# Attention phase rescheduled: outputs paired per KV group, score and softmax order changed, layer-norm steps and the last convolution taps moved

A Trainium2 kernel in Tile, reviewed for correctness before it was run.

## The reference

~~~python
import math
import jax, jax.numpy as jnp
from jax import lax
import numpy as np
D_MODEL = 1024
BATCH = 1
SEQ = 256
DEPTH = 1
MEM_LEN = 256
HEAD_DIM = 64
N_HEADS = D_MODEL // HEAD_DIM
N_KV_GROUPS = 4
HEADS_PER_GROUP = N_HEADS // N_KV_GROUPS
CMP_BLOCK = 32
CMP_STRIDE = 16
SEL_BLOCK = 64
SEL_TOP_N = 16
WINDOW = 512
Q_BLOCK = 128
SEL_Q_CHUNK = 16
CONV_CH = D_MODEL
CONV_WIDTH = 31
X_HEADS = 4
X_HEAD_DIM = D_MODEL // X_HEADS
D_FF = int(math.ceil(8 * D_MODEL / 3 / 256)) * 256
REL_BUCKETS = 32
REL_MAX_DIST = 128
EPS = 1e-6
SPLIT_SIZES = (
    2 * CONV_CH,
    N_HEADS * HEAD_DIM,
    N_KV_GROUPS * HEAD_DIM,
    N_KV_GROUPS * HEAD_DIM,
    N_KV_GROUPS * HEAD_DIM,
    N_KV_GROUPS * HEAD_DIM,
    N_KV_GROUPS * HEAD_DIM,
    N_KV_GROUPS * HEAD_DIM,
    3 * N_HEADS,
    D_MODEL,
    D_MODEL,
)
N_IN = sum(SPLIT_SIZES)
SPLIT_POINTS = tuple(int(v) for v in np.cumsum(SPLIT_SIZES)[:-1])
kernel_name = "hybrid_conformer_nsa_block"
def rms_norm(x, g):
    xf = x.astype(jnp.float32)
    y = xf * lax.rsqrt(jnp.mean(xf * xf, axis=-1, keepdims=True) + EPS)
    return (y * g.astype(jnp.float32)).astype(x.dtype)
def layer_norm(x, g, b):
    xf = x.astype(jnp.float32)
    mu = jnp.mean(xf, axis=-1, keepdims=True)
    xc = xf - mu
    y = xc * lax.rsqrt(jnp.mean(xc * xc, axis=-1, keepdims=True) + EPS)
    return (y * g.astype(jnp.float32) + b.astype(jnp.float32)).astype(x.dtype)
def t5_bucket(dist):
    n = jnp.maximum(dist, 0)
    max_exact = REL_BUCKETS // 2
    nf = jnp.maximum(n, 1).astype(jnp.float32)
    large = max_exact + (jnp.log(nf / max_exact) / math.log(REL_MAX_DIST / max_exact)
                         * (REL_BUCKETS - max_exact)).astype(jnp.int32)
    large = jnp.minimum(large, REL_BUCKETS - 1)
    return jnp.where(n < max_exact, n, large)
def masked_softmax(s, mask):
    s = jnp.where(mask, s, -1e30)
    m = jnp.max(s, axis=-1, keepdims=True)
    p = jnp.where(mask, jnp.exp(s - m), 0.0)
    return p / jnp.maximum(jnp.sum(p, axis=-1, keepdims=True), 1e-30)
def conv_module(u, dw_w, dw_b, ln_g, ln_b, pw_w):
    a, gt = jnp.split(u, 2, axis=-1)
    v = a * jax.nn.sigmoid(gt)
    v = lax.conv_general_dilated(
        v, dw_w[:, None, :], window_strides=(1,),
        padding=((CONV_WIDTH - 1, 0),),
        dimension_numbers=("NWC", "WIO", "NWC"),
        feature_group_count=CONV_CH) + dw_b
    v = jax.nn.silu(layer_norm(v, ln_g, ln_b))
    return v @ pw_w
def compress_blocks(blocks, pos, w1, w2):
    z = blocks + pos[None, None, :, None, :]
    z = jnp.einsum("bnlgd,lde->bnge", z, w1)
    return jax.nn.silu(z) @ w2
def nsa_attention(q, kc, vc, ks, vs, kw, vw, gate_logits, cmp_pos, cmp_w1, cmp_w2, rel_bias):
    B, S = q.shape[0], q.shape[1]
    G, R, Dh = N_KV_GROUPS, HEADS_PER_GROUP, HEAD_DIM
    scale = 1.0 / math.sqrt(Dh)
    qg = q.reshape(B, S, G, R, Dh)
    t = jnp.arange(S)
    n_cmp = (S - CMP_BLOCK) // CMP_STRIDE + 1
    cidx = np.arange(n_cmp)[:, None] * CMP_STRIDE + np.arange(CMP_BLOCK)[None, :]
    k_cmp = compress_blocks(kc[:, cidx], cmp_pos[0], cmp_w1[0], cmp_w2[0])
    v_cmp = compress_blocks(vc[:, cidx], cmp_pos[1], cmp_w1[1], cmp_w2[1])
    c_end = jnp.arange(n_cmp) * CMP_STRIDE + CMP_BLOCK - 1
    dist_c = t[:, None] - c_end[None, :]
    bias_c = rel_bias[t5_bucket(dist_c)].reshape(S, n_cmp, G, R).transpose(2, 3, 0, 1)
    s_c = jnp.einsum("bsgrd,bngd->bgrsn", qg, k_cmp).astype(jnp.float32) * scale + bias_c
    p_cmp = masked_softmax(s_c, dist_c >= 0)
    o_cmp = jnp.einsum("bgrsn,bngd->bsgrd", p_cmp.astype(v_cmp.dtype), v_cmp)
    n_sel = S // SEL_BLOCK
    top_n = min(SEL_TOP_N, n_sel)
    jj = np.arange(n_cmp)[:, None] * CMP_STRIDE
    mm0 = np.arange(n_sel)[None, :] * SEL_BLOCK
    overlap = ((jj < mm0 + SEL_BLOCK) & (jj + CMP_BLOCK > mm0)).astype(np.float32)
    imp = jnp.einsum("bgrsn,nm->bsgm", p_cmp, jnp.asarray(overlap))
    blk_t = (t // SEL_BLOCK)[:, None]
    mm = jnp.arange(n_sel)[None, :]
    forced = (mm == 0) | (mm == blk_t) | (mm == blk_t - 1)
    valid = mm <= blk_t
    score = jnp.where(forced[None, :, None, :], jnp.inf,
                      jnp.where(valid[None, :, None, :], imp, -jnp.inf))
    _, sel_idx = lax.top_k(score, top_n)
    ksg = ks.reshape(B, n_sel, SEL_BLOCK, G, Dh).transpose(0, 3, 1, 2, 4)
    vsg = vs.reshape(B, n_sel, SEL_BLOCK, G, Dh).transpose(0, 3, 1, 2, 4)
    bias_g = rel_bias.reshape(REL_BUCKETS, G, R)
    nc = S // SEL_Q_CHUNK
    q_ch = qg.reshape(B, nc, SEL_Q_CHUNK, G, R, Dh).swapaxes(0, 1)
    i_ch = sel_idx.reshape(B, nc, SEL_Q_CHUNK, G, top_n).swapaxes(0, 1)
    starts = jnp.arange(nc) * SEL_Q_CHUNK
    b_ix = jnp.arange(B)[:, None, None, None]
    g_ix = jnp.arange(G)[None, None, :, None]
    n_keys = top_n * SEL_BLOCK
    def sel_chunk(args):
        qc, ic, st = args
        kg = ksg[b_ix, g_ix, ic].reshape(B, SEL_Q_CHUNK, G, n_keys, Dh)
        vg = vsg[b_ix, g_ix, ic].reshape(B, SEL_Q_CHUNK, G, n_keys, Dh)
        kpos = (ic[..., None] * SEL_BLOCK + jnp.arange(SEL_BLOCK)).reshape(B, SEL_Q_CHUNK, G, n_keys)
        tq = st + jnp.arange(SEL_Q_CHUNK)
        dist = tq[None, :, None, None] - kpos
        bias = bias_g[t5_bucket(dist), g_ix]
        s = jnp.einsum("bqgrd,bqgkd->bqgrk", qc, kg).astype(jnp.float32) * scale \
            + bias.swapaxes(-1, -2)
        p = masked_softmax(s, (dist >= 0)[:, :, :, None, :])
        return jnp.einsum("bqgrk,bqgkd->bqgrd", p.astype(vg.dtype), vg)
    o_slc = lax.map(sel_chunk, (q_ch, i_ch, starts)).swapaxes(0, 1).reshape(B, S, G, R, Dh)
    nq = S // Q_BLOCK
    kwp = jnp.pad(kw, ((0, 0), (WINDOW, 0), (0, 0), (0, 0)))
    vwp = jnp.pad(vw, ((0, 0), (WINDOW, 0), (0, 0), (0, 0)))
    q_bl = qg.reshape(B, nq, Q_BLOCK, G, R, Dh).swapaxes(0, 1)
    def win_block(args):
        qb, i = args
        start = i * Q_BLOCK
        kb = lax.dynamic_slice_in_dim(kwp, start, Q_BLOCK + WINDOW, axis=1)
        vb = lax.dynamic_slice_in_dim(vwp, start, Q_BLOCK + WINDOW, axis=1)
        tq = start + jnp.arange(Q_BLOCK)
        kpos = start - WINDOW + jnp.arange(Q_BLOCK + WINDOW)
        dist = tq[:, None] - kpos[None, :]
        mask = (dist >= 0) & (dist < WINDOW) & (kpos[None, :] >= 0)
        bias = rel_bias[t5_bucket(dist)].reshape(Q_BLOCK, Q_BLOCK + WINDOW, G, R).transpose(2, 3, 0, 1)
        s = jnp.einsum("bqgrd,bkgd->bgrqk", qb, kb).astype(jnp.float32) * scale + bias
        p = masked_softmax(s, mask)
        return jnp.einsum("bgrqk,bkgd->bqgrd", p.astype(vb.dtype), vb)
    o_win = lax.map(win_block, (q_bl, jnp.arange(nq))).swapaxes(0, 1).reshape(B, S, G, R, Dh)
    g = jax.nn.sigmoid(gate_logits).reshape(B, S, 3, G, R, 1)
    o = g[:, :, 0] * o_cmp + g[:, :, 1] * o_slc + g[:, :, 2] * o_win
    return o.reshape(B, S, N_HEADS * HEAD_DIM)
def hybrid_mixer(h, w_in, conv_dw_w, conv_dw_b, conv_ln_g, conv_ln_b, conv_pw_w,
                 cmp_pos, cmp_w1, cmp_w2, w_out, rel_bias):
    B, S = h.shape[0], h.shape[1]
    (u_conv, q, kc, vc, ks, vs, kw, vw, g_nsa_heads, g_conv, g_attn) = jnp.split(
        h @ w_in, SPLIT_POINTS, axis=-1)
    kv_shape = (B, S, N_KV_GROUPS, HEAD_DIM)
    conv_out = conv_module(u_conv, conv_dw_w, conv_dw_b, conv_ln_g, conv_ln_b, conv_pw_w)
    nsa_out = nsa_attention(
        q.reshape(B, S, N_HEADS, HEAD_DIM),
        kc.reshape(kv_shape), vc.reshape(kv_shape), ks.reshape(kv_shape),
        vs.reshape(kv_shape), kw.reshape(kv_shape), vw.reshape(kv_shape),
        g_nsa_heads.reshape(B, S, 3, N_HEADS), cmp_pos, cmp_w1, cmp_w2, rel_bias)
    y = jax.nn.sigmoid(g_conv) * conv_out + jax.nn.sigmoid(g_attn) * nsa_out
    return y @ w_out
def cross_attention(h, mem, wq, wkv, wo):
    B, S = h.shape[0], h.shape[1]
    M = mem.shape[1]
    q = (h @ wq).reshape(B, S, X_HEADS, X_HEAD_DIM)
    k, v = jnp.split(mem @ wkv, 2, axis=-1)
    k = k.reshape(B, M, X_HEADS, X_HEAD_DIM)
    v = v.reshape(B, M, X_HEADS, X_HEAD_DIM)
    s = jnp.einsum("bshd,bmhd->bhsm", q, k).astype(jnp.float32) / math.sqrt(X_HEAD_DIM)
    p = jax.nn.softmax(s, axis=-1).astype(v.dtype)
    o = jnp.einsum("bhsm,bmhd->bshd", p, v).reshape(B, S, X_HEADS * X_HEAD_DIM)
    return o @ wo
def swiglu(h, w_in, w_out):
    a, b = jnp.split(h @ w_in, 2, axis=-1)
    return (jax.nn.silu(a) * b) @ w_out
def setup_inputs(seed: int = 0) -> dict:
    key = jax.random.key(seed)
    ks = jax.random.split(key, 24)
    f32 = jnp.float32
    def nrm(k, shape, scale):
        return jax.random.normal(k, shape, f32) * scale
    def gain(k, shape):
        return 1.0 + 0.02 * jax.random.normal(k, shape, f32)
    return {
        "x": jax.random.normal(ks[0], (BATCH, SEQ, D_MODEL), f32),
        "mem": jax.random.normal(ks[1], (BATCH, MEM_LEN, D_MODEL), f32),
        "norm_mix_g": gain(ks[2], (DEPTH, D_MODEL)),
        "w_in": nrm(ks[3], (DEPTH, D_MODEL, N_IN), D_MODEL ** -0.5),
        "conv_dw_w": nrm(ks[4], (DEPTH, CONV_WIDTH, CONV_CH), CONV_WIDTH ** -0.5),
        "conv_dw_b": nrm(ks[5], (DEPTH, CONV_CH), 0.02),
        "conv_ln_g": gain(ks[6], (DEPTH, CONV_CH)),
        "conv_ln_b": nrm(ks[7], (DEPTH, CONV_CH), 0.02),
        "conv_pw_w": nrm(ks[8], (DEPTH, CONV_CH, D_MODEL), CONV_CH ** -0.5),
        "cmp_pos": nrm(ks[9], (DEPTH, 2, CMP_BLOCK, HEAD_DIM), 0.1),
        "cmp_w1": nrm(ks[10], (DEPTH, 2, CMP_BLOCK, HEAD_DIM, HEAD_DIM), (CMP_BLOCK * HEAD_DIM) ** -0.5),
        "cmp_w2": nrm(ks[11], (DEPTH, 2, HEAD_DIM, HEAD_DIM), HEAD_DIM ** -0.5),
        "w_out": nrm(ks[12], (DEPTH, D_MODEL, D_MODEL), D_MODEL ** -0.5),
        "norm_x_g": gain(ks[13], (DEPTH, D_MODEL)),
        "xq_w": nrm(ks[14], (DEPTH, D_MODEL, X_HEADS * X_HEAD_DIM), D_MODEL ** -0.5),
        "xkv_w": nrm(ks[15], (DEPTH, D_MODEL, 2 * X_HEADS * X_HEAD_DIM), D_MODEL ** -0.5),
        "xo_w": nrm(ks[16], (DEPTH, X_HEADS * X_HEAD_DIM, D_MODEL), (X_HEADS * X_HEAD_DIM) ** -0.5),
        "norm_ffn_g": gain(ks[17], (DEPTH, D_MODEL)),
        "ffn_in_w": nrm(ks[18], (DEPTH, D_MODEL, 2 * D_FF), D_MODEL ** -0.5),
        "ffn_out_w": nrm(ks[19], (DEPTH, D_FF, D_MODEL), D_FF ** -0.5),
        "rel_bias": nrm(ks[20], (REL_BUCKETS, N_HEADS), 0.5),
        "final_norm_g": gain(ks[21], (D_MODEL,)),
    }
def reference(x, mem, norm_mix_g, w_in, conv_dw_w, conv_dw_b, conv_ln_g, conv_ln_b,
              conv_pw_w, cmp_pos, cmp_w1, cmp_w2, w_out, norm_x_g, xq_w, xkv_w, xo_w,
              norm_ffn_g, ffn_in_w, ffn_out_w, rel_bias, final_norm_g):
    for l in range(DEPTH):
        h = rms_norm(x, norm_mix_g[l])
        x = x + hybrid_mixer(h, w_in[l], conv_dw_w[l], conv_dw_b[l], conv_ln_g[l], conv_ln_b[l],
                             conv_pw_w[l], cmp_pos[l], cmp_w1[l], cmp_w2[l], w_out[l], rel_bias)
        h = rms_norm(x, norm_x_g[l])
        x = x + cross_attention(h, mem, xq_w[l], xkv_w[l], xo_w[l])
        h = rms_norm(x, norm_ffn_g[l])
        x = x + swiglu(h, ffn_in_w[l], ffn_out_w[l])
    return rms_norm(x, final_norm_g)
_drawn_inputs = setup_inputs
def setup_inputs(seed=0):
    import zlib
    import numpy as np
    out = dict(_drawn_inputs(seed))
    spreads = {}
    factors = {'norm_mix_g': 6.244,
     'conv_dw_b': 11.177,
     'conv_ln_g': 20.724,
     'conv_ln_b': 21.775,
     'cmp_pos': 3.526,
     'norm_x_g': 142.515,
     'norm_ffn_g': 11.169,
     'final_norm_g': 20.835}
    for name, (base, spread) in spreads.items():
        noise = np.random.default_rng([zlib.crc32(name.encode()), seed]).standard_normal(out[name].shape)
        drawn = base * np.exp(spread * noise) if base else spread * noise
        out[name] = __import__('jax').numpy.asarray(drawn.astype(out[name].dtype))
    for name, factor in factors.items():
        out[name] = (out[name] * factor).astype(out[name].dtype)
    return out
~~~

## The kernel before

This version passed the check below.

Parts that the change does not touch are left out, as marked.

~~~python
import math
from contextlib import ExitStack
from itertools import chain
import concourse.bass as bass
import concourse.tile as tile
from concourse import mybir
from concourse._compat import with_exitstack
F32 = mybir.dt.float32
F32R = mybir.dt.float32r
AF = mybir.ActivationFunctionType
ALU = mybir.AluOpType
AX = mybir.AxisListType
P = 128
D = 1024
S = 256
NB = D // P
HEADS = 16
GROUPS = 4
HD = 64
TAPS = 31
PAD = TAPS - 1
D_FF = 2816
NF = D_FF // P
BUCKETS = 32
MAX_DIST = 128
EPS = 1e-6
BIG = 1e30
NCMP = 15
MIX = 6
FIRST_G, LAST_G = 23, 14
PERIODS, AFTER, LEFT = (6, 6, 6, 5, 5, 5, 5, 2), 2, 2
WARM = 10
CHUNKS = (
    [f"k{j}" for j in range(4)] + [f"u{j}" for j in range(8)]
    + ["kc", "vc"] + [f"q{j}" for j in range(4)] + ["ks", "kw", "vs", "vw"]
    + [f"ga{j}" for j in range(4)] + [f"gc{j}" for j in range(4)]
    + [f"pw{j}" for j in range(4)] + [f"wo{j}" for j in range(4)]
    + [f"xq{j}" for j in range(4)] + [f"v{j}" for j in range(4)]
    + [f"xo{j}" for j in range(4)] + [f"f{j}" for j in range(NF)]
)
CHUNK_AT = {n: i for i, n in enumerate(CHUNKS)}
PP_GMIX, PP_GX, PP_GF, PP_GO, PP_LG, PP_LB, PP_DB = (NB * i for i in range(7))
PP_DW = 7 * NB
PP_POS = PP_DW + NB * TAPS
PP_W2K = PP_POS + 32
PP_W2V = PP_W2K + P
PP_END = PP_W2V + HD
CP_ID, CP_CM, CP_HM = 0, P, P + 2
CP_GS = CP_HM + 8
CP_END = CP_GS + 3 * HEADS
def _buckets():
    half = BUCKETS // 2
    ratio = MAX_DIST // half
    res = []
    for n in range(S):
        if n < half:
            res.append(n)
            continue
        b = half
        while b < BUCKETS - 1 and n ** half >= half ** half * ratio ** (b + 1 - half):
            b += 1
        res.append(b)
    return res
def _groups():
    far = [S - 1 - (16 * n + 31) for n in range(16)]
    rows = [(_buckets()[d] + 1 if d >= 0 else 0) + 1 for d in far]
    groups, n = [], 0
    while n < 16:
        m = n
        while m < 16 and sum(rows[n:m + 1]) <= P:
            m += 1
        groups.append(list(range(n, m)))
        n = m
    return rows, groups
CROWS, CGROUPS = _groups()
RT_CB = 512
RT_END = RT_CB + 16 * HEADS
# ... lines 78 to 93 left out
):
    nc = tc.nc
    PSUM = bass.MemoryType.PSUM
    sb = ctx.enter_context(tc.tile_pool(name="sb", bufs=1))
    mmp = ctx.enter_context(tc.tile_pool(name="mmp", bufs=2, space=PSUM))
    axp = ctx.enter_context(tc.tile_pool(name="axp", bufs=1, space=PSUM))
    drp = ctx.enter_context(tc.tile_pool(name="drp", bufs=1, space=bass.MemoryType.DRAM))
    def long(name, slot, shape=(P, NB, S), dt=F32):
        return sb.tile(list(shape), dt, tag=f"L{slot}", name=name)
    def longs(names, slots, dt=F32R):
        return [long(n, i, dt=dt) for n, i in zip(names, slots)]
    def twin(name, dt=F32R):
        t = sb.tile([P, 2, NB, S], dt, tag="LL", name=name)
        return t, t[:, 0], t[:, 1]
    def small(name, shape, dt=F32, tag=None, bufs=1):
        return sb.tile(shape, dt, tag=tag or name, name=name, bufs=bufs)
    def bank(name):
        four.append(0)
        if "s" in four[0] and len(four) % 2:
            return axp.tile([P, 2, S], F32, tag="s", name=name, bufs=2)
        return mmp.tile([P, 2, S], F32, tag="mm", name=name)
    four = ["s"]
    def aux(name, shape, tag, bufs):
        return axp.tile(shape, F32, tag=tag, name=name, bufs=bufs)
# ... lines 118 to 132 left out
    def split(w, shape, name):
        hi = small(f"{name}h", shape, F32R, tag="whi", bufs=4)
        lo = small(f"{name}l", shape, F32R, tag="wlo", bufs=4)
        n = 2 if name == "k1_0" else shape[1]
        with behind(*first.get(name, ())):
            copies = [nc.scalar.activation(hi[:, at:at + n], w[:, at:at + n], AF.Copy) for at in range(0, shape[1], n)]
            for at in range(0, shape[1], n):
                low = nc.vector.tensor_tensor(out=lo[:, at:at + n], in0=w[:, at:at + n], in1=f(hi[:, at:at + n]), op=ALU.subtract)
        splits[name] = copies[-1], low
        return hi, lo
    first, splits = {}, {}
    def behind(*marks):
        stack = ExitStack()
        for m in marks:
# ... lines 147 to 173 left out
    last = []
    def in_line():
        return behind(*last)
    def rows(ps, w, x, i, nat=False, line=True):
        for row, (wi, xi) in enumerate(((0, 0), (0, 1), (1, 0))):
            for b in range(2):
# ... lines 180 to 191 left out
    in_order = CHUNKS[CHUNK_AT["ks"]:CHUNK_AT["pw0"]]
    def gemm(name, x, nat=False):
        ps = bank(f"ps_{name}")
        for i in range(2):
# ... lines 196 to 227 left out
    def newton(v, name):
# ... lines 229 to 238 left out
        return g
    def rnorm(sq, name, scale=1.0, tag="o"):
        ps = aux(f"rn_{name}", [P, 2, 2], tag, 1)
        sqs = sq if isinstance(sq, list) else [sq]
# ... lines 243 to 323 left out
    def taps_g(j, ts):
        y = yt[:, j:j + 2]
        for t in ts:
            pr = y if t == 0 else small(f"vw{j}_{t}", [P, 2, S], tag="vw", bufs=4)
            for i in range(2):
# ... lines 329 to 331 left out
                else:
                    nc.scalar.activation(pr[:, i], v, AF.Identity, scale=w, bias=col(PP_DB, j + i) if t == 0 else 0.0)
            if t > 0:
                nc.gpsimd.tensor_tensor(out=y, in0=y, in1=pr, op=ALU.add)
            yield
    def joined(j, other):
        nc.gpsimd.tensor_tensor(out=yt[:, j:j + 2], in0=yt[:, j:j + 2], in1=other, op=ALU.add)
        yield
    part01, part67 = (small(n, [P, 2, S], tag="pr", bufs=4) for n in ("part01", "part67"))
    taps = range(TAPS)
    on_v = chain(taps_v(0, taps[FIRST_G:], part01), taps_v(2, taps, yt[:, 2:4]), taps_v(6, taps[LAST_G:], part67))
    on_g = chain(taps_g(0, taps[:FIRST_G]), joined(0, part01), taps_g(6, taps[:LAST_G]), taps_g(4, taps), joined(6, part67))
    def convolve(n_v, n_g, *marks):
        here = tc.cur_priority
        tc.cur_priority = here + 1500
        with behind(*marks):
            for _ in range(n_v):
                next(on_v, None)
            for _ in range(n_g):
                next(on_g, None)
        tc.cur_priority = here
    for j in range(NB):
        ps = gemm(f"u{j}", h)
        sg = small(f"sg{j}", [P, S], tag="sg", bufs=3)
        act = nc.scalar.activation(sg, ps[:, 1], AF.Sigmoid)
        vec = nc.vector.tensor_tensor(out=vt[j][:, PAD:], in0=ps[:, 0], in1=sg, op=ALU.mult)
        convolve((0, 4, 6, 6, 8, 8, 10, 12)[j], (0, 2, 3, 3, 4, 4, 4, 4)[j], act, vec)
    with behind(loads["u5_1"]):
        ahead("vc", 10)
    tables = long("tables", 12, (P, RT_END + len(CGROUPS) * S))
    relt, cbt = tables[:, 0:RT_END], tables[:, RT_END:].rearrange("p (i q) -> p i q", q=S)
    with behind(loads["u6_1"]):
        nc.sync.dma_start(relt, rel)
        nc.sync.dma_start(cbt, cb)
    rel_ps = aux("rel_ps", [P, 384], "s", 2)
    nc.tensor.matmul(rel_ps, lhsT=relt[:, 0:P], rhs=relt[:, P:512],
                     start=True, stop=True)
    nsc = small("nsc", [P, 2, HEADS, 16])
    cb_ps = aux("cb_ps", [P, 2, 16, HEADS], "s", 2)
    for qb in range(2):
        for i, ns in enumerate(CGROUPS):
            n0, n1 = ns[0], ns[-1] + 1
            nc.tensor.matmul(cb_ps[:, qb, n0:n1].rearrange("p n h -> p (n h)"), lhsT=cbt[:, i, qb * P:qb * P + P],
                             rhs=relt[:, RT_CB + 16 * n0:RT_CB + 16 * n1], start=True, stop=True)
    nc.scalar.activation(nsc, cb_ps.rearrange("p q n h -> p q h n"), AF.Copy)
    rel_sb = small("rel_sb", [HEADS, 384], tag="pr", bufs=4)
    nc.scalar.activation(rel_sb, rel_ps[:HEADS], AF.Copy)
    line = drp.tile([HEADS, 8, 384], F32, name="line")
    nc.sync.dma_start(line, rel_sb.unsqueeze(1).to_broadcast([HEADS, 8, 384]))
    row = line[:]
    def bias_of(hp):
# ... lines 383 to 386 left out
        return t
    w1t = long("w1t", 14, (P, 2, 16, HD))
    with behind(loads["u7_1"]):
        nc.sync.dma_start(w1t, w1)
    zz = small("zz", [P, 2, 4 * 64], tag="pr", bufs=4)
    nc.vector.memset(zz, 0.0)
    kvt = long("kvt", 11, (P, 2, GROUPS, S))
    zins = long("zins", 13, (P, 2, 16, GROUPS, 16))
    for kv, name in enumerate(("kc", "vc")):
        ps = whole(name, hf)
        kc = kvt[:, kv]
        nc.scalar.activation(kc[0:64, 0::2, :], ps[0:64], AF.Copy)
        nc.scalar.activation(kc[64:128, 0::2, 0:S - 1], ps[0:64, :, 1:S], AF.Copy)
        nc.scalar.activation(kc[0:64, 1::2, :], ps[64:128], AF.Copy)
        act = nc.scalar.activation(kc[64:128, 1::2, 0:S - 1], ps[64:128, :, 1:S], AF.Copy)
        zin = zins[:, kv]
        nc.vector.memset(zin[:, :, :, NCMP:], 0.0)
        view = kc
        vec = nc.vector.tensor_tensor(
# ... lines 406 to 408 left out
            in1=ppt[:, PP_POS + 16 * kv:PP_POS + 16 * kv + 16].unsqueeze(2).unsqueeze(3).to_broadcast(
                [P, 16, GROUPS, NCMP]), op=ALU.add)
        convolve(10 - 2 * kv, 5, act, vec)
    kcp = small("kcp", [P, GROUPS, 2, 16], F32R)
    vcs = small("vcs", [P, 2, HD], tag="sg", bufs=3)
    vals = long("vals", 12, (P, 2, HEADS * HD))
    vcm = vals[:, 0].rearrange("p (h d) -> p h d", h=HEADS)
    vst = vals[:, 1].rearrange("p (t b c) -> p t b c", t=2, b=2)
    def hidden():
        z_ps = aux("z_ps", [P, 64], "o", 1)
        for l in range(16):
            for kv in range(2):
                nc.tensor.matmul(z_ps[HD * kv:HD * kv + HD], lhsT=w1t[:, kv, l], rhs=zins[:, kv, l].rearrange("p g n -> p (g n)"),
                                 start=l == 0, stop=l == 15)
        zs = small("zs", [P, 64], tag="zs", bufs=2)
        nc.scalar.activation(zs, z_ps, AF.Sigmoid)
        nc.vector.tensor_tensor(out=zz[:HD, 0, :64], in0=z_ps[:HD], in1=zs[:HD], op=ALU.mult)
        nc.vector.tensor_tensor(out=zs[HD:], in0=z_ps[HD:], in1=zs[HD:], op=ALU.mult)
        nc.vector.tensor_copy(
            zz[HD:, 1].rearrange("p (g r n) -> p g r n", g=GROUPS, r=4),
            zs[HD:].rearrange("p (g n) -> p g n", g=GROUPS).unsqueeze(2).to_broadcast([HD, GROUPS, 4, 16]))
    def compressed():
        kc_ps = aux("kc_ps", [P, GROUPS, 16], "s0", 1)
        nc.tensor.matmul(kc_ps, lhsT=ppt[:, PP_W2K:PP_W2K + P], rhs=zz[:, 0, :64].rearrange("p (g n) -> p g n", g=GROUPS),
                         start=True, stop=True)
        part(kcp[:, :, 0], kcp[:, :, 1], kc_ps[:])
        vc_ps = aux("vc_ps", [P, 2, HD], "o", 1)
        for i in range(2):
            nc.tensor.matmul(vc_ps[:, i], lhsT=zz[:, 1, i * P:i * P + P], rhs=ppt[:, PP_W2V:PP_W2V + HD],
                             start=True, stop=True)
        nc.scalar.activation(vcs, vc_ps, AF.Copy)
    qt = twin("qt")[1:]
    for j in range(4):
        ps = whole(f"q{j}", hf)
        q0, q1 = ([qt[j // 2][:, 4 * (j % 2) + 2 * b + k] for b in range(2)] for k in range(2))
        for b in range(2):
            nc.scalar.activation(q0[b][0:64], ps[0:64, b], AF.Copy, scale=-0.125)
            act = nc.scalar.activation(q1[b][64:128], ps[64:128, b], AF.Copy, scale=-0.125)
        for b in range(2):
            nc.vector.scalar_tensor_tensor(out=q0[b][64:128], in0=ps[0:64, b], scalar=-0.125, in1=f(q0[b][0:64]),
                                           op0=ALU.mult, op1=ALU.subtract)
            vec = nc.vector.scalar_tensor_tensor(out=q1[b][0:64], in0=ps[64:128, b], scalar=-0.125, in1=f(q1[b][64:128]),
                                                 op0=ALU.mult, op1=ALU.subtract)
        convolve((12, 11, 8, 0)[j], 5, act, vec)
        with behind(*last):
            if j == 0:
                hidden()
            elif j == 2:
                compressed()
    kdh, kdl = (long(n, i, (P, GROUPS, 2, S), F32R) for n, i in (("kdh", 10), ("kdl", 14)))
    for br, name in enumerate(("ks", "kw")):
        ps = gemm(name, h)
        for lo, g in ((0, 0), (64, 1)):
            for to in (lo, 64 - lo):
                act = nc.scalar.activation(kdh[to:to + 64, g::2, br], ps[lo:lo + 64], AF.Copy)
        for lo, g in ((0, 0), (64, 1)):
            for to in (lo, 64 - lo):
                vec = nc.vector.tensor_tensor(out=kdl[to:to + 64, g::2, br], in0=ps[lo:lo + 64],
                                              in1=f(kdh[lo:lo + 64, g::2, br]), op=ALU.subtract)
        convolve(0, 3, act, vec)
    for br, name in enumerate(("vs", "vw")):
        ps = gemm_nat(name, h)
        act = nc.scalar.activation(vst[:, :, br], ps, AF.Copy)
        convolve(2 * TAPS * br, 3 + TAPS * br, act, splits[name + "_1"][1])
    ng = 3 * HEADS
    wg = small("wg", [P, NB, 64], tag="w", bufs=3)
    nc.sync.dma_start(wg, wgn)
    g_ps = aux("g_ps", [P, S], "s0", 1)
    for kb in range(NB):
        nc.tensor.matmul(g_ps[64 * (kb % 2):64 * (kb % 2) + 64], lhsT=wg[:, kb], rhs=hf[:, kb], start=kb < 2, stop=kb >= NB - 2)
    sgn = small("sgn", [P, S], tag="sg", bufs=3)
    igd = small("igd", [P, HEADS, 2, 2])
    igc = small("igc", [P, 2, HEADS])
    nc.scalar.activation(sgn, g_ps, AF.Copy)
    sga, sgc = longs(("sga", "sgc"), (11, 13), F32)
    ysum = small("ysum", [P, 2, S], tag="vw", bufs=4)
    def layer_norm_sum():
        nc.gpsimd.tensor_tensor(out=ysum, in0=yt[:, 0:2], in1=yt[:, 2:4], op=ALU.add)
        for j in (6, 4):
            nc.gpsimd.tensor_tensor(out=ysum, in0=ysum, in1=yt[:, j:j + 2], op=ALU.add)
        return folded(ysum, nc.gpsimd)
    def layer_norm_squares(total):
        mu = aux("mu", [P, S], "o", 1)
        nc.tensor.matmul(mu, lhsT=ones, rhs=total, start=True, stop=True)
        ssum = small("ssum", [P, 2, S], tag="vw", bufs=4)
        for j in range(0, NB, 2):
            js = slice(j, j + 2)
            nc.vector.tensor_tensor(out=yt[:, js], in0=yt[:, js], in1=mu.unsqueeze(1).to_broadcast([P, 2, S]),
                                    op=ALU.subtract)
            if j == 0:
                nc.scalar.activation(ssum, yt[:, js], AF.Square)
            else:
                sq2 = small(f"sq2_{j}", [P, 2, S], tag="vt", bufs=4)
                nc.scalar.activation(sq2, yt[:, js], AF.Square)
                nc.gpsimd.tensor_tensor(out=ssum, in0=ssum, in1=sq2, op=ALU.add)
        return folded(ssum, nc.gpsimd)
    def layer_norm_scale(r):
        rl = small("rl", [P, S], tag="sg", bufs=3)
        nc.scalar.activation(rl, spread(r, "l"), AF.Copy)
        for j in range(0, NB, 2):
            js = slice(j, j + 2)
            nc.vector.tensor_tensor(out=yt[:, js], in0=yt[:, js], in1=rl.unsqueeze(1).to_broadcast([P, 2, S]), op=ALU.mult)
    def gate(j, few=iter(())):
        ps = bank(f"ps_ga{j}")
        for i in range(2):
            for _ in rows(ps, halved(f"ga{j}", i), h, i):
                for _ in range(3):
                    next(few, None)
        return nc.scalar.activation(sga[:, 2 * j:2 * j + 2], ps, AF.Sigmoid)
    gate(0)
    gt_ps = aux("gt_ps", [P, 2, ng], "o", 1)
    for tb in range(2):
        nc.tensor.matmul(gt_ps[:, tb], lhsT=sgn[:, tb * P:tb * P + P], rhs=cpt[:, CP_GS:CP_GS + ng], start=tb == 0, stop=tb == 1)
    sgt = small("sgt", [P, 2, ng], tag="sg", bufs=3)
    nc.scalar.activation(sgt, gt_ps, AF.Sigmoid)
    nc.vector.reciprocal(igc, sgt[:, :, 0:HEADS])
    nc.vector.reciprocal(igd.rearrange("p h t b -> p t b h"),
                         sgt[:, :, HEADS:3 * HEADS].rearrange("p t (b h) -> p t b h", b=2))
    sums = small("sums", [P, HEADS, 2, 2])
    sumc = small("sumc", [P, 2, HEADS])
    mins = small("mins", [P, HEADS, 2, 2])
    def qh(hd, qb):
        return qt[hd // 8][:, hd % 8, qb * P:qb * P + P]
    def compressed_scores():
        for qb in range(2):
            cs_ps = aux(f"cs_ps{qb}", [P, HEADS, 2, 16], "pt", 2)
            for hd in range(HEADS):
                with in_line():
                    last[:] = [nc.tensor.matmul(cs_ps[:, hd], lhsT=qh(hd, qb), rhs=kcp[:, hd // 4], start=True, stop=True)]
                yield
            for i in range(2):
                nc.vector.tensor_tensor(out=nsc[:, qb], in0=cs_ps[:, :, i], in1=nsc[:, qb], op=ALU.add)
    few = compressed_scores()
    gate(1, few)
    four[0] = ""
    gate(2, few)
    for _ in few:
        pass
    mc = small("mc", [P, 2, HEADS])
    nc.vector.tensor_reduce(out=mc, in_=nsc, axis=AX.X, op=ALU.min)
    vec = nc.vector.tensor_tensor(out=nsc, in0=nsc, in1=mc.unsqueeze(3).to_broadcast([P, 2, HEADS, 16]),
                                  op=ALU.subtract)
    hm = cpt[:, CP_HM:CP_HM + 8].unsqueeze(2).to_broadcast([P, 8, HD])
    with behind(vec):
        for i in range(2):
            nc.vector.tensor_tensor(out=vcm[:, 8 * i:8 * i + 8], in0=vcs[:, i].unsqueeze(1).to_broadcast([P, 8, HD]),
                                    in1=hm, op=ALU.mult)
    def heads_of(hp):
        return 2 * hp, 2 * hp + 1
    def scores(hp):
        g = hp // 2
        nbp = bias_of(hp)
        s0 = aux(f"s0_{hp}", [P, 2, 2, P], "s0", 1)
        p0 = small(f"p0_{hp}", [P, 2, 2, P], tag="p0", bufs=2)
        p1 = []
        for k, hd in enumerate(heads_of(hp)):
            s1 = aux(f"s1_{hd}", [P, 2, S], "s", 2)
            with in_line():
                for i, t in enumerate((kdh, kdl)):
                    nc.tensor.matmul(s1, lhsT=qh(hd, 1), rhs=t[:, g].rearrange("p b t -> p (b t)"), start=i == 0, stop=i == 1)
                for i, t in enumerate((kdh, kdl)):
                    mm = nc.tensor.matmul(s0[:, k], lhsT=qh(hd, 0), rhs=t[:, g, :, 0:P], start=i == 0, stop=i == 1)
            p1.append(small(f"p1_{hd}", [P, 2, S], tag="pr", bufs=4))
            for br in range(2):
                nc.vector.tensor_tensor_reduce(out=p1[k][:, br], in0=s1[:, br], in1=nbp[:, k], scale=1.0, scalar=3e38,
                                               op0=ALU.add, op1=ALU.min, accum_out=mins[:, hd, 1, br:br + 1])
        last[:] = [mm]
        for k, hd in enumerate(heads_of(hp)):
            for br in range(2):
                nc.vector.tensor_tensor_reduce(out=p0[:, k, br], in0=s0[:, k, br], in1=nbp[:, k, P:S], scale=1.0, scalar=3e38,
                                               op0=ALU.add, op1=ALU.min, accum_out=mins[:, hd, 0, br:br + 1])
        return p0, p1
    def weights(hp, p0, p1):
        exp = []
        for k, hd in enumerate(heads_of(hp)):
            for br in range(2):
                exp.append(nc.scalar.activation(p1[k][:, br], p1[k][:, br], AF.Exp, scale=-1.0, bias=mins[:, hd, 1, br:br + 1],
                                                accum_out=sums[:, hd, 1, br:br + 1]))
        for k, hd in enumerate(heads_of(hp)):
            for br in range(2):
                exp.append(nc.scalar.activation(p0[:, k, br], p0[:, k, br], AF.Exp, scale=-1.0, bias=mins[:, hd, 0, br:br + 1],
                                                accum_out=sums[:, hd, 0, br:br + 1]))
        sc = sums[:, 2 * hp:2 * hp + 2].rearrange("p h t b -> p (h t b)")
        nc.vector.scalar_tensor_tensor(out=sc, in0=sc, scalar=1e-30, in1=igd[:, 2 * hp:2 * hp + 2].rearrange("p h t b -> p (h t b)"),
                                       op0=ALU.max, op1=ALU.mult)
        nc.vector.reciprocal(sc, sc)
        for k, hd in enumerate(heads_of(hp)):
            for br in range(2):
                nc.vector.tensor_scalar(out=p1[k][:, br], in0=p1[k][:, br], scalar1=sums[:, hd, 1, br:br + 1],
                                        scalar2=None, op0=ALU.mult)
                nc.vector.tensor_scalar(out=p0[:, k, br], in0=p0[:, k, br], scalar1=sums[:, hd, 0, br:br + 1],
                                        scalar2=None, op0=ALU.mult)
        return exp
    copies = []
    def turned(name, srcs):
        ps = aux(f"pt_{name}", [P, 4, P], *(("pt", 2) if name[0] == "a" else ("s0", 1)))
        with in_line():
            for i, src in enumerate(srcs):
                mm = nc.tensor.transpose(ps[:, i], src, ident)
        last[:] = [mm]
        t = small(f"ptt_{name}", [P, 4, P], tag="vt" if name[0] == "a" else "vw", bufs=4)
        copies.append(nc.scalar.activation(t, ps, AF.Copy))
        return t
    def output(hp, ta, tb):
        o_ps = aux(f"o_{hp}", [P, S], "o", 1)
        gs = slice(hp // 2 * HD, hp // 2 * HD + HD)
        with in_line():
            nc.tensor.matmul(o_ps, lhsT=vcm[:, 2 * hp:2 * hp + 2].rearrange("p h d -> p (h d)"), rhs=pct[:, hp // 4],
                             start=True, stop=False)
            for br in range(2):
                for k in range(2):
                    nc.tensor.matmul(o_ps[HD * k:HD * k + HD, P:S], lhsT=vst[:, 1, br, gs], rhs=tb[:, 2 * k + br],
                                     start=False, stop=False)
                for k in range(2):
                    mm = nc.tensor.matmul(o_ps[HD * k:HD * k + HD], lhsT=vst[:, 0, br, gs],
                                          rhs=ta[k][:, 2 * br:2 * br + 2].rearrange("p t q -> p (t q)"),
                                          start=False, stop=br == 1)
        last[:] = [mm]
        nc.vector.tensor_tensor(out=sga[:, hp], in0=o_ps, in1=sga[:, hp], op=ALU.mult)
    p = [scores(0)]
    mark = gate(3)
    with behind(mark):
        comp = nc.scalar.activation(nsc, nsc, AF.Exp, scale=-1.0)
    nc.vector.tensor_reduce(out=sumc, in_=nsc, axis=AX.X, op=ALU.add)
    nc.vector.scalar_tensor_tensor(out=sumc, in0=sumc, scalar=1e-30, in1=igc, op0=ALU.max, op1=ALU.mult)
    nc.vector.reciprocal(sumc, sumc)
    nc.vector.tensor_tensor(out=sumc, in0=sumc, in1=cpt[:, CP_CM:CP_CM + 2].unsqueeze(2).to_broadcast([P, 2, HEADS]), op=ALU.mult)
    nc.vector.tensor_tensor(out=nsc, in0=nsc, in1=sumc.unsqueeze(3).to_broadcast([P, 2, HEADS, 16]), op=ALU.mult)
    with behind(comp):
        weights(0, *p[0])
    vxh, vxl = (long(n, i, (P, 2, D), F32R) for n, i in (("vxh", 2), ("vxl", 3)))
    def between():
        for name in [f"gc{j}" for j in range(4)] + [f"v{j}" for j in range(4)]:
            j, gc = int(name[-1]), name[0] == "g"
            ps = bank(f"ps_{name}")
            for i in range(2):
                for n, _ in enumerate(rows(ps, halved(name, i), h if gc else mem, i, not gc)):
                    if i and n == 2:
                        if gc:
                            nc.scalar.activation(sgc[:, 2 * j:2 * j + 2], ps, AF.Copy)
                        else:
                            part(vxh[:, :, 256 * j:256 * j + 256], vxl[:, :, 256 * j:256 * j + 256], ps[:])
                    yield
    work = between()
    def rest(n):
        for _ in range(n):
            next(work)
    total = layer_norm_sum()
    rest(6)
    pct = small("pct", [P, 2, S], tag="vw", bufs=4)
    held_back = None
    for hp, n in enumerate(PERIODS):
        if hp < 7:
            p.append(scores(hp + 1))
            exp = weights(hp + 1, *p[hp + 1])
        with behind(*last):
            if hp == 2:
                total = layer_norm_squares(total)
            elif hp == 3:
                total = rnorm(total, "l")
            elif hp == 4:
                layer_norm_scale(total)
        rest(n - AFTER)
        if held_back:
            output(*held_back)
        p0, p1 = p[hp]
        ta = [turned(f"a{hd}", [q for br in range(2) for q in (p0[:, k, br], p1[k][:, br, 0:P])])
              for k, hd in enumerate(heads_of(hp))]
        tb = turned(f"b{hp}", [p1[k][:, br, P:S] for k in range(2) for br in range(2)])
        if hp == 0:
            pc_ps = aux("pc_ps", [P, 4, P], "o", 1)
            with in_line():
                for qb in range(2):
                    for i in range(2):
                        mm = nc.tensor.transpose(pc_ps[:, 2 * i + qb], nsc[:, qb, 8 * i:8 * i + 8].rearrange("p h n -> p (h n)"), ident)
            last[:] = [mm]
            nc.scalar.activation(pct.rearrange("p i q -> p (i q)"), pc_ps.rearrange("p i q -> p (i q)"), AF.Copy)
        held_back = hp, ta, tb
        rest(AFTER)
    rest(LEFT)
    output(*held_back)
    def pw(j):
        js = slice(2 * j, 2 * j + 2)
        nc.vector.tensor_tensor(out=sgc[:, js], in0=gemm(f"pw{j}", (zh, zl)), in1=sgc[:, js], op=ALU.mult)
    def silu_and_gate(first_mark, gate_mark):
        marks = [first_mark]
        for j in range(0, NB, 2):
            js = slice(j, j + 2)
            with behind(*marks[-2:]):
                for k in (j, j + 1):
                    nc.scalar.activation(yt[:, k], yt[:, k], AF.Silu, scale=col(PP_LG, k), bias=col(PP_LB, k))
                marks.append(part(zh[:, js], zl[:, js], yt[:, js])[0])
        with behind(marks[-1], gate_mark):
            for j in range(4):
                js = slice(2 * j, 2 * j + 2)
                nc.scalar.activation(sgc[:, js], sgc[:, js], AF.Sigmoid)
    four[0] = "s"
    _, zh, zl = twin("z")
    yh, yl = longs(("yh", "yl"), (10, 14))
    silu_and_gate(copies[-4], copies[-1])
    for j in range(4):
        pw(j)
    for j in range(4):
        js = slice(2 * j, 2 * j + 2)
        nc.vector.tensor_tensor(out=sgc[:, js], in0=sgc[:, js], in1=sga[:, js], op=ALU.add)
        part(yh[:, js], yl[:, js], sgc[:, js])
    def residual(products, xin, gain, name, slots):
        xo = long(f"x_{name}", slots[0])
        g, gh, gl = twin(f"g_{name}") if len(slots) == 1 else (None, *longs((f"gh_{name}", f"gl_{name}"), slots[1:]))
        acc = small(f"acc_{name}", [P, S], tag="vw", bufs=4)
        for j, (n, ps) in enumerate(products):
            js = slice(2 * j, 2 * j + 2)
            nc.vector.tensor_tensor(out=xo[:, js], in0=ps, in1=xin[:, js], op=ALU.add)
            s2 = small(f"s2_{n}", [P, 2, S], tag="pr", bufs=4)
            nc.scalar.activation(s2, xo[:, js], AF.Square)
            for b in range(2):
                k = 2 * j + b
                nc.scalar.activation(gh[:, k], xo[:, k], AF.Copy, scale=col(gain, k))
                nc.vector.scalar_tensor_tensor(out=gl[:, k], in0=xo[:, k], scalar=col(gain, k), in1=f(gh[:, k]),
                                               op0=ALU.mult, op1=ALU.subtract)
                if k == 0:
                    nc.gpsimd.tensor_copy(acc, s2[:, b])
                else:
                    nc.gpsimd.tensor_tensor(out=acc, in0=acc, in1=s2[:, b], op=ALU.add)
        return xo, (gh, gl) if g is None else g, acc
    xr = long("xr", 9)
    with behind(loads["pw3_1"]):
        nc.sync.dma_start(xr, xt)
    x1, xg, acc1 = residual(by_halves([f"wo{j}" for j in range(4)], (yh, yl)), xr, PP_GX, "1", (0, 1, 6))
# ... lines 738 to 740 left out
    for j in range(4):
        ps = gemm(f"xq{j}", xg)
        qh_, ql_ = (small(f"xq{c}{j}", [P, 2, S], F32R, tag="vt", bufs=4) for c in "hl")
        part(qh_[:], ql_[:], ps[:])
        s_ps = aux(f"xs{j}", [P, 2, S], "s", 2)
        for qb in range(2):
            cs = slice(qb * P, qb * P + P)
            for db in range(2):
                product(s_ps[:, qb], qh_[:, db, cs], ql_[:, db, cs], kxh[:, 2 * j + db], kxl[:, 2 * j + db],
                        db == 0, db == 1)
        nc.vector.tensor_reduce(out=xmax[:, j], in_=s_ps, axis=AX.X, op=ALU.max)
        nc.vector.scalar_tensor_tensor(out=xneg[:, j], in0=xmax[:, j], scalar=-1.0, in1=r16, op0=ALU.mult, op1=ALU.mult)
        px = small(f"px{j}", [P, 2, S], tag="pr", bufs=4)
        for qb in range(2):
            nc.scalar.activation(px[:, qb], s_ps[:, qb], AF.Exp, scale=r16[:, qb:qb + 1], bias=xneg[:, j, qb:qb + 1],
                                 accum_out=xsum[:, j, qb:qb + 1])
        nc.vector.reciprocal(xsum[:, j], xsum[:, j])
        for qb in range(2):
            nc.vector.tensor_scalar(out=px[:, qb], in0=px[:, qb], scalar1=xsum[:, j, qb:qb + 1], scalar2=None,
                                    op0=ALU.mult)
        pt = aux(f"xpt{j}", [P, 2, S], "pt", 2)
        for mb in range(2):
            for qb in range(2):
                nc.tensor.transpose(pt[:, mb, qb * P:qb * P + P], px[:, qb, mb * P:mb * P + P], ident)
        js = slice(2 * j, 2 * j + 2)
        part(pxh[:, js], pxl[:, js], pt[:])
    for j in range(4):
        o_ps = aux(f"xo_ps{j}", [P, 2, S], "o", 1)
        for db in range(2):
            cs = slice(256 * j + db * P, 256 * j + db * P + P)
            for mb in range(2):
                product(o_ps[:, db], vxh[:, mb, cs], vxl[:, mb, cs], pxh[:, 2 * j + mb], pxl[:, 2 * j + mb], mb == 0, mb == 1)
        js = slice(2 * j, 2 * j + 2)
        part(oxh[:, js], oxl[:, js], o_ps[:])
    x2, fg, acc2 = residual(by_halves([f"xo{j}" for j in range(4)], (oxh, oxl)), x1, PP_GF, "2", (10,))
    rf = small("rf", [P, S], tag="vw", bufs=4)
    nc.scalar.activation(rf, spread(rnorm(acc2, "3"), "3"), AF.Copy)
    uh, ul = (longs([f"u{c}{i}" for i in range(3)], ss) for c, ss in (("h", (4, 2, 1)), ("l", (5, 3, 6))))
    def residual_first():
        banks = [[aux(f"fo{c}_{tb}", [P, 512], t, n) for tb, (t, n) in enumerate(ts)]
                 for c, ts in enumerate(((("pt", 2), ("pt", 2)), (("o", 1), ("s0", 1))))]
        for c in range(2):
            for tb in range(2):
                for k in range(4):
                    nc.tensor.matmul(banks[c][tb][:, k * P:k * P + P], lhsT=x2[:, 4 * c + k, tb * P:tb * P + P], rhs=ident,
                                     is_transpose=True, start=k == 0, stop=False)
        return banks
    gf = long("gf", 11, (P, 2, 512))
    nc.sync.dma_start(gf, gfo)
    for j in range(NF):
        hs = chunk(f"f{j}")
        ab = small(f"ab{j}", [P, 2, S], tag="pr", bufs=4)
        for b in range(2):
            ps = bank(f"ps_f{j}_{b}") if j % 2 == 0 else aux(f"ps_f{j}_{b}", [P, 2, S], "s", 2)
            cs = slice(b * P, b * P + P)
            for kb in range(NB):
                nc.tensor.matmul(ps, lhsT=hs[kb // 4][0][:, kb % 4, cs], rhs=fg[:, :, kb], start=kb == 0, stop=False)
            for kb in range(NB):
                nc.tensor.matmul(ps[:, 1], lhsT=hs[kb // 4][1][:, kb % 4, cs], rhs=fg[:, 0, kb], start=False, stop=kb == NB - 1)
            nc.scalar.activation(ab[:, b], ps[:, 0], AF.Copy)
            nc.vector.tensor_tensor(out=ab[:, b], in0=ps[:, 1], in1=ab[:, b], op=ALU.add)
        nc.vector.tensor_tensor(out=ab, in0=ab, in1=rf.unsqueeze(1).to_broadcast([P, 2, S]), op=ALU.mult)
        sl = small(f"sl{j}", [P, S], tag="sg", bufs=3)
# ... lines 804 to 806 left out
        if j == 2:
            accs = residual_first()
    with tc.issue_after(silu.ins):
        roots("roots1")
    x3 = long("x3", 0, (P, 2, 2, 512))
    junk = long("junk", 9, (P, 2, 2, 512))
    ss, rr = small("ss", [P, 2, 2]), small("rr", [P, 2])
    wide = slice(0, 512)
    def to_output(c, tb, his, los):
        ts = slice(tb * P, tb * P + P)
        for k0, hi in his.items():
            for k in range(2):
                kb = k0 + k
                th, tl = (u[kb // 8][:, kb % 8, ts] for u in (uh, ul))
                for t, w in ((th, hi), (th, los[k0]), (tl, hi)):
                    nc.tensor.matmul(accs[c][tb], lhsT=t, rhs=w[:, k], start=False, stop=kb == NF - 1 and t is tl)
    def square(tb, c, cs, at):
        nc.scalar.activation(junk[:, tb, c, cs], accs[c][tb][:, cs], AF.Square, accum_out=ss[:, tb, at:at + 1])
    def gained(tb, c, cs):
        nc.vector.tensor_tensor(out=x3[:, tb, c, cs], in0=accs[c][tb][:, cs], in1=gf[:, c, cs], op=ALU.mult)
# ... lines 827 to 864 left out
_OUTS = [((S, D), "float32")]
def kernel(**inputs):
# ... lines 867 to 945 left out
    for name, a in ins.items():
        a = _np.ascontiguousarray(a)
        arrays[f"in_{name}_dram"] = a
        args.append(nc.dram_tensor(f"in_{name}_dram", a.shape, _mybir.dt.from_np(a.dtype), kind="ExternalInput").ap())
    for i, (shape, dtype) in enumerate(_OUTS):
        dt = _mybir.dt.from_np(_np.dtype(dtype))
        args.append(nc.dram_tensor(f"out_{i}_dram", shape, dt, kind="ExternalOutput").ap())
# ... lines 953 to 958 left out
~~~

## The change

The change tightens the attention phase. Two head pairs of one KV group now share a full PSUM bank `o_ps`, so one vector multiply gates both. Each pair's scores run as later half, earlier halves, later half, the earlier half is reduced and exponentiated first, and the "b" transposes come before the "a" ones. The layer-norm steps, the background matmul quota (`FIRST`, `PERIODS`) and the tail of the gpsimd convolution chain are moved to places where their engines should have room.

~~~diff
--- before.py
+++ after.py
@@ -27,9 +27,9 @@
 BIG = 1e30
 NCMP = 15
 MIX = 6
 FIRST_G, LAST_G = 23, 14
-PERIODS, AFTER, LEFT = (6, 6, 6, 5, 5, 5, 5, 2), 2, 2
+FIRST, PERIODS, AFTER, LEFT = 6, (7, 5, 6, 5, 6, 5, 4, 2), 2, 2
 WARM = 10
 CHUNKS = (
     [f"k{j}" for j in range(4)] + [f"u{j}" for j in range(8)]
     + ["kc", "vc"] + [f"q{j}" for j in range(4)] + ["ks", "kw", "vs", "vw"]
@@ -468,9 +468,9 @@
         convolve(0, 3, act, vec)
     for br, name in enumerate(("vs", "vw")):
         ps = gemm_nat(name, h)
         act = nc.scalar.activation(vst[:, :, br], ps, AF.Copy)
-        convolve(2 * TAPS * br, 3 + TAPS * br, act, splits[name + "_1"][1])
+        convolve(2 * TAPS * br, 3 - br, act, splits[name + "_1"][1])
     ng = 3 * HEADS
     wg = small("wg", [P, NB, 64], tag="w", bufs=3)
     nc.sync.dma_start(wg, wgn)
     g_ps = aux("g_ps", [P, S], "s0", 1)
@@ -539,8 +539,9 @@
             for i in range(2):
                 nc.vector.tensor_tensor(out=nsc[:, qb], in0=cs_ps[:, :, i], in1=nsc[:, qb], op=ALU.add)
     few = compressed_scores()
     gate(1, few)
+    convolve(0, TAPS, splits["ga1_0"][0])
     four[0] = ""
     gate(2, few)
     for _ in few:
         pass
@@ -559,36 +560,41 @@
         g = hp // 2
         nbp = bias_of(hp)
         s0 = aux(f"s0_{hp}", [P, 2, 2, P], "s0", 1)
         p0 = small(f"p0_{hp}", [P, 2, 2, P], tag="p0", bufs=2)
-        p1 = []
-        for k, hd in enumerate(heads_of(hp)):
+        s1s, p1 = [], []
+        def later_half(hd):
             s1 = aux(f"s1_{hd}", [P, 2, S], "s", 2)
             with in_line():
                 for i, t in enumerate((kdh, kdl)):
-                    nc.tensor.matmul(s1, lhsT=qh(hd, 1), rhs=t[:, g].rearrange("p b t -> p (b t)"), start=i == 0, stop=i == 1)
+                    mm = nc.tensor.matmul(s1, lhsT=qh(hd, 1), rhs=t[:, g].rearrange("p b t -> p (b t)"), start=i == 0, stop=i == 1)
+            last[:] = [mm]
+            s1s.append(s1)
+        later_half(2 * hp)
+        for k, hd in enumerate(heads_of(hp)):
+            with in_line():
                 for i, t in enumerate((kdh, kdl)):
                     mm = nc.tensor.matmul(s0[:, k], lhsT=qh(hd, 0), rhs=t[:, g, :, 0:P], start=i == 0, stop=i == 1)
-            p1.append(small(f"p1_{hd}", [P, 2, S], tag="pr", bufs=4))
-            for br in range(2):
-                nc.vector.tensor_tensor_reduce(out=p1[k][:, br], in0=s1[:, br], in1=nbp[:, k], scale=1.0, scalar=3e38,
-                                               op0=ALU.add, op1=ALU.min, accum_out=mins[:, hd, 1, br:br + 1])
         last[:] = [mm]
+        later_half(2 * hp + 1)
         for k, hd in enumerate(heads_of(hp)):
             for br in range(2):
                 nc.vector.tensor_tensor_reduce(out=p0[:, k, br], in0=s0[:, k, br], in1=nbp[:, k, P:S], scale=1.0, scalar=3e38,
                                                op0=ALU.add, op1=ALU.min, accum_out=mins[:, hd, 0, br:br + 1])
+        for k, hd in enumerate(heads_of(hp)):
+            p1.append(small(f"p1_{hd}", [P, 2, S], tag="pr", bufs=4))
+            for br in range(2):
+                nc.vector.tensor_tensor_reduce(out=p1[k][:, br], in0=s1s[k][:, br], in1=nbp[:, k], scale=1.0, scalar=3e38,
+                                               op0=ALU.add, op1=ALU.min, accum_out=mins[:, hd, 1, br:br + 1])
         return p0, p1
     def weights(hp, p0, p1):
         exp = []
-        for k, hd in enumerate(heads_of(hp)):
-            for br in range(2):
-                exp.append(nc.scalar.activation(p1[k][:, br], p1[k][:, br], AF.Exp, scale=-1.0, bias=mins[:, hd, 1, br:br + 1],
-                                                accum_out=sums[:, hd, 1, br:br + 1]))
-        for k, hd in enumerate(heads_of(hp)):
-            for br in range(2):
-                exp.append(nc.scalar.activation(p0[:, k, br], p0[:, k, br], AF.Exp, scale=-1.0, bias=mins[:, hd, 0, br:br + 1],
-                                                accum_out=sums[:, hd, 0, br:br + 1]))
+        for qb in range(2):
+            for k, hd in enumerate(heads_of(hp)):
+                for br in range(2):
+                    t = p1[k][:, br] if qb else p0[:, k, br]
+                    exp.append(nc.scalar.activation(t, t, AF.Exp, scale=-1.0, bias=mins[:, hd, qb, br:br + 1],
+                                                    accum_out=sums[:, hd, qb, br:br + 1]))
         sc = sums[:, 2 * hp:2 * hp + 2].rearrange("p h t b -> p (h t b)")
         nc.vector.scalar_tensor_tensor(out=sc, in0=sc, scalar=1e-30, in1=igd[:, 2 * hp:2 * hp + 2].rearrange("p h t b -> p (h t b)"),
                                        op0=ALU.max, op1=ALU.mult)
         nc.vector.reciprocal(sc, sc)
@@ -608,24 +614,32 @@
         last[:] = [mm]
         t = small(f"ptt_{name}", [P, 4, P], tag="vt" if name[0] == "a" else "vw", bufs=4)
         copies.append(nc.scalar.activation(t, ps, AF.Copy))
         return t
-    def output(hp, ta, tb):
-        o_ps = aux(f"o_{hp}", [P, S], "o", 1)
-        gs = slice(hp // 2 * HD, hp // 2 * HD + HD)
+    def output(g, turns):
+        o_ps = aux(f"o_{g}", [P, 2, S], "o", 1)
+        gs = slice(g * HD, g * HD + HD)
         with in_line():
-            nc.tensor.matmul(o_ps, lhsT=vcm[:, 2 * hp:2 * hp + 2].rearrange("p h d -> p (h d)"), rhs=pct[:, hp // 4],
-                             start=True, stop=False)
+            for i in range(2):
+                hp = 2 * g + i
+                mm = nc.tensor.matmul(o_ps[:, i], lhsT=vcm[:, 2 * hp:2 * hp + 2].rearrange("p h d -> p (h d)"),
+                                      rhs=pct[:, hp // 4], start=i == 0, stop=False)
+        last[:] = [mm]
+        for i, (ta, tb) in enumerate(turns):
             for br in range(2):
-                for k in range(2):
-                    nc.tensor.matmul(o_ps[HD * k:HD * k + HD, P:S], lhsT=vst[:, 1, br, gs], rhs=tb[:, 2 * k + br],
-                                     start=False, stop=False)
-                for k in range(2):
-                    mm = nc.tensor.matmul(o_ps[HD * k:HD * k + HD], lhsT=vst[:, 0, br, gs],
-                                          rhs=ta[k][:, 2 * br:2 * br + 2].rearrange("p t q -> p (t q)"),
-                                          start=False, stop=br == 1)
-        last[:] = [mm]
-        nc.vector.tensor_tensor(out=sga[:, hp], in0=o_ps, in1=sga[:, hp], op=ALU.mult)
+                with in_line():
+                    for k in range(2):
+                        mm = nc.tensor.matmul(o_ps[HD * k:HD * k + HD, i, P:S], lhsT=vst[:, 1, br, gs], rhs=tb[:, 2 * k + br],
+                                              start=False, stop=False)
+                last[:] = [mm]
+                with in_line():
+                    for k in range(2):
+                        mm = nc.tensor.matmul(o_ps[HD * k:HD * k + HD, i], lhsT=vst[:, 0, br, gs],
+                                              rhs=ta[k][:, 2 * br:2 * br + 2].rearrange("p t q -> p (t q)"),
+                                              start=False, stop=i + br == 2)
+                last[:] = [mm]
+        gs = slice(2 * g, 2 * g + 2)
+        nc.vector.tensor_tensor(out=sga[:, gs], in0=o_ps, in1=sga[:, gs], op=ALU.mult)
     p = [scores(0)]
     mark = gate(3)
     with behind(mark):
         comp = nc.scalar.activation(nsc, nsc, AF.Exp, scale=-1.0)
@@ -653,41 +667,44 @@
     def rest(n):
         for _ in range(n):
             next(work)
     total = layer_norm_sum()
-    rest(6)
+    rest(FIRST)
     pct = small("pct", [P, 2, S], tag="vw", bufs=4)
-    held_back = None
+    turns = []
     for hp, n in enumerate(PERIODS):
         if hp < 7:
             p.append(scores(hp + 1))
-            exp = weights(hp + 1, *p[hp + 1])
+            with behind(*copies[-3:]):
+                weights(hp + 1, *p[hp + 1])
         with behind(*last):
-            if hp == 2:
-                total = layer_norm_squares(total)
-            elif hp == 3:
+            if hp == 3:
                 total = rnorm(total, "l")
-            elif hp == 4:
+            elif hp == 5:
                 layer_norm_scale(total)
         rest(n - AFTER)
-        if held_back:
-            output(*held_back)
+        if len(turns) == 2:
+            output(hp // 2 - 1, turns)
+            turns = []
         p0, p1 = p[hp]
+        tb = turned(f"b{hp}", [p1[k][:, br, P:S] for k in range(2) for br in range(2)])
         ta = [turned(f"a{hd}", [q for br in range(2) for q in (p0[:, k, br], p1[k][:, br, 0:P])])
               for k, hd in enumerate(heads_of(hp))]
-        tb = turned(f"b{hp}", [p1[k][:, br, P:S] for k in range(2) for br in range(2)])
+        turns.append((ta, tb))
         if hp == 0:
             pc_ps = aux("pc_ps", [P, 4, P], "o", 1)
             with in_line():
                 for qb in range(2):
                     for i in range(2):
                         mm = nc.tensor.transpose(pc_ps[:, 2 * i + qb], nsc[:, qb, 8 * i:8 * i + 8].rearrange("p h n -> p (h n)"), ident)
             last[:] = [mm]
             nc.scalar.activation(pct.rearrange("p i q -> p (i q)"), pc_ps.rearrange("p i q -> p (i q)"), AF.Copy)
-        held_back = hp, ta, tb
+        elif hp == 1:
+            with behind(*last, *copies[-3:]):
+                total = layer_norm_squares(total)
         rest(AFTER)
     rest(LEFT)
-    output(*held_back)
+    output(3, turns)
     def pw(j):
         js = slice(2 * j, 2 * j + 2)
         nc.vector.tensor_tensor(out=sgc[:, js], in0=gemm(f"pw{j}", (zh, zl)), in1=sgc[:, js], op=ALU.mult)
     def silu_and_gate(first_mark, gate_mark):
~~~

## The check

The check is the build for the chip, then a run in the instruction-level simulator with its race detector on. The run must end, and the outputs must be finite and agree with the reference within bounds. The ways it can end:

A. it passes
B. a data race: two accesses to the same memory (SBUF, PSUM or DRAM) that nothing orders, a PSUM bank conflict among them
C. a semaphore race: a wait that different increments can meet, or an increment or clear that is not ordered with a wait and can change what the wait sees
D. deadlock or hang: instructions wait on each other for ever, whether the build finds the cycle, the simulator stops, or the run times out
E. NaN or inf turns up in an output or on the way
F. wrong values: finite, but they differ from the reference by more than the check allows
G. a read of memory that was never written or still holds another tile's data, or an access out of bounds
H. the build refuses the kernel: no space, an operand or instruction that the hardware rules do not allow, or a check of the builder such as low-precision accumulation
I. the chip stops the program with an error

## The review, before the run

**Slots of tag "vt" (4 buffers): least trusted.** Outputs now wait for two head pairs, so a0–a3 fill all four slots after `hp == 1`. `layer_norm_squares` is emitted right there and needs three more slots, for sq2_2, sq2_4 and sq2_6. They come free only after `output(0)`, which is emitted at `hp == 2`. This is a wait on later code, so it needs a cycle check:
- `output(0)` needs tag "o", held by `mu`. `mu` is released by four vector subtracts, and none of them reads an sq2 tile.
- The PE chain up to it is `rest(2)`, `scores(3)`, `rest(4)`. Its PSUM slots are freed by vector reduces and ACT copies that do not wait on sq2.
- `weights(3)` sits behind copies b1, a2, a3, which precede the squares in tag order.
- Afterwards sq2 takes three slots and a4 the fourth. a5 takes a slot freed by a gpsimd add into `ssum`.

There is no cycle. The blocked ACT squares can be passed by other ready work.

**Tag "vw" (4).** First writes run taps, ysum, b0, pct, b1, ssum, b2, b3. `ssum` follows `mu`, which is enough to free ysum's slot, or its folded copy. b2 and b3 take the slots of b0 and b1 after `output(0)`. `pct` stays to the end, leaving three slots for two live b tiles and `ssum`. The early `tile()` call for `ysum` takes no slot before its first write.

**Tag "o" (1).** The order is pc_ps, mu, o_0, rn_l, o_1, then the later ones. Each is released by work that does not need its successor. `rn_l` depends on sq2, but by then `output(0)` is already past.

**Tags "s", "s0", "pt", "p0", "pr".** s0_{hp+1} waits for the copy of pt_b{hp-1}. p0_{hp+1} and the next p1 tiles wait for the transposes of `hp-1`. All of these are earlier code.

**PSUM accumulation.** `o_ps` is [P, 2, 256] fp32, exactly one bank. Only `start=i == 0` starts, on all 128 partitions. The Trainium skill's PSUM page says that such a matmul clears the bits of the whole bank, so the i=1 matmul overwrites and later ones add. Matmuls into the same bank of one tile keep their queue order, so i=1 cannot overtake. `stop=i + br == 2` marks only the second half. `gt_ps` already used this start and stop pattern and passed.

**Indices.** `output(hp // 2 - 1, turns)` fires at hp 2, 4, 6 with g = 0, 1, 2, and `output(3, turns)` ends it. hp = 2g+i matches `vcm[:, 2 * hp:2 * hp + 2]`, `pct[:, hp // 4]` and `sga[:, 2g:2g+2]`. The vst slice `g * HD` equals the old `hp // 2 * HD`.

**Generator counts.** `between` yields 8·2·3 = 48. The quota is 6 + (7+5+6+5+6+5+4+2 = 40) + 2 = 48, so `next(work)` never runs out and nothing is dropped.

**Convolution.** `on_g` has 23+1+14+31+1 = 70 steps. Calls up to the vw chunk make 24+10+20+6+3+2 = 65. The new `convolve(0, TAPS, ...)` finishes the last 5, before `layer_norm_sum`. `part67` is complete by the vw call, ahead of `joined(6, part67)`. The mark `splits["ga1_0"]` follows the naming of `splits[name + "_1"]` and is set by `gate(1)`.

**Scores and weights.** `s1s[0]` and `s1s[1]` are appended in head order. `mins` and `sums` are indexed by `qb` as before: 0 with p0, 1 with p1. Exp in place is unchanged.

**Ordering marks.** `behind(*copies[-3:])` is empty at hp 0. Later it names ACT copies of the previous pair, always earlier code. `copies[-4]` and `copies[-1]` are still valid ACT instructions.

**Layer norm.** The sequence is sum, squares (hp 1), `rnorm` (hp 3), scale (hp 5), then silu. Data dependencies on `yt` and `total` order it.

**Numerics and space.** The products and the sum per output element are the same. No new tag appears, and `o_ps` fits the bank already reserved.

A 89%, B 1%, C 0.5%, D 5%, E 0.5%, F 2%, G 1%, H 1%, I 0%.

Forecast: A.

## The result

The version passed the check. It also gave the right result on a Trainium2 chip.

## Which parts matter

Each of these was run through the same check:

- the change without its part at lines 580 to 590 (from `return p0, p1`) of the kernel before: was refused by the build ("IndexError: list index out of range /   line 968, in kernel: tile_hybrid_block(tc, *args) /   line 649, in tile_hybrid_block: weights(0, *p[0])")

## Why

**Tag "vt", four slots.** In code order the first writes are a0, a1 (`hp == 0`), a2, a3 and then sq2_2, sq2_4, sq2_6 (`hp == 1`), then a4, a5 (`hp == 2`).

The waiter is the square that first writes sq2_2, and all four slots belong to a0–a3. Their last readers are the matmuls of `output(0)`, emitted later, at `hp == 2`. So earlier code waits on later code, which is safe only if `output(0)` needs nothing from the squares:
- Its bank, tag "o", is held by `mu`. Four vector subtracts release it, and none reads an sq2 tile.
- Its PE line runs through `scores(3)`, whose slots are released by reduces, transposes and copies that need no sq2 tile.
- By the visible quota, gc3 has begun in the background matmuls by then. It can use gc1's bank, whose copy comes at `hp == 0`.

The small slip here is moving `rnorm(total, "l")` from `hp == 3` to `hp == 2`, ahead of `output(0)`. By its default `tag="o"`, rn_l would come before o_0 in the single slot. rn_l needs the summed squares, the squares need a0–a3 released, and `output(0)` would need rn_l released. That is a cycle (not run).

**One bank for two head pairs.** `o_ps` is [P, 2, 256] fp32, 2 KiB per partition. Only the i=0 matmul has `start=i == 0`, over 128 partitions. By the Trainium skill's PSUM page a starting matmul clears the written-bits of the whole bank, so the i=1 matmul overwrites its columns and the later ones add.

With `start=True` on both, the second start would clear the first pair's bits. On the chip the next matmul there would then replace the compressed-attention term: finite wrong values (not run). The bank costs no space, because `pc_ps` already used a full bank under tag "o".

**Convolution tail.** `on_g` has 23+1+14+31+1 = 70 steps. The calls up to the vw chunk take 24+10+20+6+3+2 = 65, leaving four taps of `taps_g(4, taps)` and `joined(6, part67)`. The added `convolve(0, TAPS, splits["ga1_0"][0])` emits them before `layer_norm_sum()` reads `yt`. Since `next(on_g, None)` is silent about unfinished work, cutting to `3 - br` without that line would drop five steps with no build error (not run).

**Background quota.** Old and new both total 6 + 40 + 2 = 48, so `next(work)` is called as often as in the version that passed.

**Scores and weights.** `p1` starts empty and is now filled just before `return p0, p1`. The run without that part, which also held the merged `qb` loop, shows the dependence. The earlier `p1.append` was gone and the new one absent, so `weights(0, *p[0])` got an empty list and the build stopped with "IndexError: list index out of range". `mins` and `sums` keep index 0 with p0 and 1 with p1, so the merged `qb` loop pairs them as before.

**Not settled.** That single run shows only that two edits belong together. Apart from the passing runs of the whole version, no run isolates the slot order, the start flag or the added `convolve`. The bodies of `rows`, `folded`, `spread` and `behind` are not printed in full, so the argument about their slots is by reading. Whether the change saves time is not shown.

## On a chip

The Trainium skill's PSUM page says a matmul that clears another group's written-bits gives wrong numbers on the chip with no error, and that a bank collision raises one; a simulator pass alone leaves open whether its model of both matches the silicon. Here a Trainium2 run also gave the right result, which closes the question for that run only.

## The review in hindsight

The forecast was right. The deciding step was seeing that the waiter on tag "vt" is emitted before the code that releases its slots ("This is a wait on later code, so it needs a cycle check") and then following the bank, the PE line and the copies of `output(0)` without finding an sq2 tile. The "o" order with "`rn_l` depends on sq2, but by then `output(0)` is already past" closed a path that could have made a cycle.

One step is weaker than it looks. "`between` yields 8·2·3 = 48" relies on the number of yields in `rows`, whose body is not printed in full. The firmer ground was in the diff: the old quota, 6 + 40 + 2, is also 48, and that version passed.

The review also says the "vt" slots come free only after `output(0)`. More exactly, a0 and a1 are last read by its i=0 matmuls, a2 and a3 by its i=1 matmuls. This does not change the result.

## What to carry to other kernels

When results are held back longer before use, list the first writes of each tag in code order and find any tile whose slot is released only by later code. Then check that the later code needs nothing, including a single-slot PSUM tag, from the one that waits.

When two accumulation groups are open at once in one PSUM bank and the same 32-partition quadrants, check that only the first matmul issued there starts, that it covers every quadrant they write, and that their columns are disjoint. When a generator's quota is cut in one place, count its steps against all the calls, because a `next` is silent about what was never emitted.
